# A change to a kernel

A Trainium2 kernel in Tile. Each change is traced through the code before it is run; then its result is given, and at the end why.

## The inputs

From the reference program:

~~~python
D_MODEL = 1024
BATCH = 1
SEQ = 1024
DEPTH = 2
N_MIXERS = 2
RMS_EPS = 1e-6
ROPE_THETA = 10000.0
Q_BLOCK = 128
MAX_POS_OFFSET = 4096
DA_HEADS = 8
DA_QK_DIM = 64
DA_V_DIM = 2 * DA_QK_DIM
DA_WIDTH = DA_HEADS * DA_V_DIM
MLA_HEADS = 8
MLA_Q_LORA = 384
MLA_KV_LORA = 256
MLA_NOPE = 128
MLA_ROPE = 64
MLA_V = 128
MLA_WIDTH = MLA_HEADS * MLA_V
MLA_IN = MLA_Q_LORA + MLA_KV_LORA + MLA_ROPE + MLA_WIDTH
kernel_name = "hybrid_diffattn_mla_adaln_encoder"
_drawn_inputs = setup_inputs
def setup_inputs(seed: int = 0) -> dict:
    key = jax.random.key(seed)
    ks = jax.random.split(key, 24)
    f32 = jnp.float32
    nrm = lambda k, shape, fan_in: jax.random.normal(k, shape, f32) * (fan_in ** -0.5)
    gain = lambda k, n: 1.0 + 0.02 * jax.random.normal(k, (n,), f32)
    D = D_MODEL
    x = jax.random.normal(ks[0], (BATCH, SEQ, D), f32)
    c = jax.random.normal(ks[1], (BATCH, D), f32)
    offs = jax.random.randint(ks[2], (BATCH, 1), 0, MAX_POS_OFFSET, dtype=jnp.int32)
    positions = offs + jnp.arange(SEQ, dtype=jnp.int32)[None, :]
    return {
        "x": x,
        "c": c,
        "positions": positions,
        "ada_w0": nrm(ks[3], (D, 3 * D), D),
        "ada_b0": 0.02 * jax.random.normal(ks[4], (3 * D,), f32),
        "norm_g0": gain(ks[5], D),
        "w_in0": nrm(ks[6], (D, 4 * DA_WIDTH), D),
        "lam_q1": 0.1 * jax.random.normal(ks[7], (DA_QK_DIM,), f32),
        "lam_k1": 0.1 * jax.random.normal(ks[8], (DA_QK_DIM,), f32),
        "lam_q2": 0.1 * jax.random.normal(ks[9], (DA_QK_DIM,), f32),
        "lam_k2": 0.1 * jax.random.normal(ks[10], (DA_QK_DIM,), f32),
        "subln_g": gain(ks[11], DA_V_DIM),
        "w_out0": nrm(ks[12], (DA_WIDTH, D), DA_WIDTH),
        "ada_w1": nrm(ks[13], (D, 3 * D), D),
        "ada_b1": 0.02 * jax.random.normal(ks[14], (3 * D,), f32),
        "norm_g1": gain(ks[15], D),
        "w_in1": nrm(ks[16], (D, MLA_IN), D),
        "q_a_norm_g": gain(ks[17], MLA_Q_LORA),
        "w_q_b": nrm(ks[18], (MLA_Q_LORA, MLA_HEADS * (MLA_NOPE + MLA_ROPE)), MLA_Q_LORA),
        "kv_a_norm_g": gain(ks[19], MLA_KV_LORA),
        "w_kv_b": nrm(ks[20], (MLA_KV_LORA, MLA_HEADS * (MLA_NOPE + MLA_V)), MLA_KV_LORA),
        "w_out1": nrm(ks[21], (MLA_WIDTH, D), MLA_WIDTH),
        "final_norm_g": gain(ks[22], D),
    }
def setup_inputs(seed=0):
    import zlib
    import numpy as np
    out = dict(_drawn_inputs(seed))
    spreads = {}
    factors = {'ada_b0': 2.765,
     'norm_g0': 6.017,
     'lam_q1': 200.0,
     'lam_k1': 64.0,
     'lam_q2': 8.0,
     'lam_k2': 8.0,
     'subln_g': 6.983,
     'ada_b1': 4.924,
     'norm_g1': 8.0,
     'q_a_norm_g': 8.0,
     'kv_a_norm_g': 8.0,
     'final_norm_g': 19.962}
    for name, (base, spread) in spreads.items():
        noise = np.random.default_rng([zlib.crc32(name.encode()), seed]).standard_normal(out[name].shape)
        drawn = base * np.exp(spread * noise) if base else spread * noise
        out[name] = __import__('jax').numpy.asarray(drawn.astype(out[name].dtype))
    for name, factor in factors.items():
        out[name] = (out[name] * factor).astype(out[name].dtype)
    return out
~~~

## The kernel

This version passes the check below. Parts that the changes do not touch are left out, as marked.

~~~python
import math
from contextlib import ExitStack
import numpy as np
import concourse.bass as bass
import concourse.tile as tile
from concourse import mybir
from concourse._compat import with_exitstack
from concourse.masks import make_identity
F32 = mybir.dt.float32
F32R = mybir.dt.float32r
I32 = mybir.dt.int32
BF16 = mybir.dt.bfloat16
AF = mybir.ActivationFunctionType
ALU = mybir.AluOpType
AX = mybir.AxisListType
PSUM = bass.MemoryType.PSUM
DRAM = bass.MemoryType.DRAM
P = 128
D = 1024
T = 1024
NT = T // P
KT = D // P
HF = 512
NH = 8
QL = 384
KVL = 256
EPS = 1e-6
_W = [("c", KT), ("norm_g0", KT), ("ada_bsh0", KT), ("ada_bsc0", KT), ("norm_g1", KT), ("ada_bsh1", KT),
      ("ada_bsc1", KT), ("subln_g", 1), ("q_a_norm_g", 3), ("kv_a_norm_g", 2), ("inv", 1)]
VEC, NVEC = {}, 0
# ... lines 31 to 33 left out
DEF = 7
DEF1 = 0
FILL0 = ((1, 1, 1, 1, 1, 1), (1, 1, 1, 1, 1, 1))
PIN0 = ""
PIN7 = 1
FILL1 = ((1, 0, 1, 0), (0, 1, 0, 0)) * 4
PIN1 = ""
SPL1 = 2
Z_PRE = 8
PRE0 = (0,0,0,0,0,1,2,3)
PRE1 = (0, 0, 0, 0, 0, 1, 2, 2)
OW0 = (3, 3)
OP0 = (6, 4)
OW1 = (2, 4)
OP1 = (12, 4)
LAST = [((0, 1, 2, 3),), ((0, 1), (2,), (3,))]
Z_LAST = 2
G_WAIT = 4
ADA_B = 5
X1_AT = 6
WQ_AT = 6
TAB_AT = 8
H_ACT = ()
SQ = 0
HL_V = (0,)
SKEW1 = 3
X_ACT0 = (0, 2)
X_ACT1 = ()
ADA_FIRST = True
FIN_LAG = 1
SKEW = 2
# ... lines 65 to 67 left out
def f32v(ap):
    return ap.bitcast(F32)
@with_exitstack
def trunk(ctx: ExitStack, tc: tile.TileContext, A, out):
# ... lines 72 to 74 left out
        def __init__(self, eng, letter):
            self.eng, self.letter = eng, letter
        def __getattr__(self, name):
            op = getattr(self.eng, name)
            def call(*args, **kw):
                ins = op(*args, **kw)
                if self.letter in pinned:
                    tc.keep_in_program_order(ins)
                return ins
            return call
    SP = nc.sync
    PE, V, S, G = Eng(nc.tensor, "p"), Eng(nc.vector, "v"), Eng(nc.scalar, "s"), Eng(nc.gpsimd, "g")
    def pool(stack, name, bufs=1, side="left", space=None):
        kw = dict(name=name, bufs=bufs, reuse_waits="tile")
        if space is not None:
            kw["space"] = space
            if space == DRAM:
                kw.pop("reuse_waits")
        else:
            kw["side"] = side
        return stack.enter_context(tc.tile_pool(**kw))
    const = pool(ctx, "const")
    sm = pool(ctx, "sm", bufs=4)
    pst = ExitStack()
    ps = None
    NB = {}
    psa = pool(ctx, "psacc", bufs=1, space=PSUM)
    turn = 0
    def psum(name, **tags):
        nonlocal ps, turn
        pst.close()
        NB.clear()
        NB.update(tags)
        turn = 0
        ps = pool(pst, name, bufs=1, space=PSUM)
    def bank(tag, name, shape=None):
        nonlocal turn
        if tag == "acc":
            turn += 1
            if (turn - 1) % (2 + NB.get("accx", 0)) < 2:
                return psa.tile([P, HF], F32, name=name, tag="acc", bufs=2)
            tag = "accx"
        return ps.tile(shape or [P, HF], F32, name=name, tag=tag, bufs=NB[tag])
    dr = pool(ctx, "dr", bufs=1, space=DRAM)
    wst = pool(ctx, "wst", side="right")
    vS = [[dr.tile([4, 2, P, 2, 4, P], F32, name=f"vS{l}_{f}") for f in range(2)] for l in range(2)]
    oS = [dr.tile([NH, 2, P, HF], F32, name=f"oS{l}") for l in range(2)]
    x1S = dr.tile([NT, P, D], F32, name="x1S")
    zS = dr.tile([NH, 2, P, HF], F32, name="zS")
    gateS = [dr.tile([1, D], F32, name=f"gateS{l}") for l in range(2)]
    ident = const.tile([P, P], F32, name="ident")
    make_identity(nc, ident)
    ones = const.tile([P, P], F32, name="ones")
    V.memset(ones, 1.0)
    onesr = const.tile([P, 2], F32R, name="onesr")
    V.tensor_copy(onesr, ones[:, 0:2])
    cosT = const.tile([P, T], F32, name="cosT")
    sinT = const.tile([P, T], F32, name="sinT")
    vec = const.tile([P, NVEC], F32, name="vec")
    SP.dma_start(vec, A["vec"])
    def part(name):
        lo, n = VEC[name]
        return vec[:, lo : lo + n]
    csb = part("c")
    sc = const.tile([P, KT], F32, name="sc")
    et = sm.tile([P, KT], F32, name="et")
    S.activation(et, csb, AF.Exp, scale=-1.0)
    V.tensor_scalar(et, et, 1.0, None, op0=ALU.add)
    V.reciprocal(et, et)
    V.tensor_mul(sc, csb, et)
    mods = []
    for l in range(2):
        a_ = const.tile([P, KT], F32, name=f"moda{l}")
        b_ = const.tile([P, KT], F32, name=f"modb{l}")
        mods.append((part(f"norm_g{l}"), part(f"ada_bsh{l}"), part(f"ada_bsc{l}"), a_, b_))
    g8 = const.tile([P, 1], F32, name="g8")
    V.tensor_scalar(g8, part("subln_g"), 0.5 * (1.0 - LAM0), None, op0=ALU.mult)
    qag, kvg, inv = part("q_a_norm_g"), part("kv_a_norm_g"), part("inv")
    neglam = const.tile([P, 1], F32, name="neglam")
    def rsqrt(w, n, y=None):
        if y is None:
            y = sm.tile([P, n], F32, name="rq_y")
        t = sm.tile([P, n], F32, name="rq_t")
        V.tensor_scalar(y.bitcast(I32), w.bitcast(I32), -0.5, float(0x5F3759DF), op0=ALU.mult, op1=ALU.add)
        for _ in range(3):
            V.tensor_mul(t, w, y)
            V.scalar_tensor_tensor(out=t, in0=t, scalar=-0.5, in1=y, op0=ALU.mult, op1=ALU.mult)
            V.scalar_tensor_tensor(out=y, in0=t, scalar=1.5, in1=y, op0=ALU.add, op1=ALU.mult)
        return y
    def mm3(psum, ah, al, bh, bl, first, last):
        PE.matmul(psum, ah, bh, start=first, stop=False)
        PE.matmul(psum, ah, bl, start=False, stop=False)
        PE.matmul(psum, al, bh, start=False, stop=last)
    def load_strip(srcs, nks, wp=None, pair_of=None):
        hi, lo = [], []
        for src, nk in zip(srcs, nks):
            raw = wst.tile([P, HF], F32, name="wraw", tag="wraw", bufs=2)
            SP.dma_start(raw[:, : nk * P], src)
            n = nk * P
            if pair_of:
                h_, l_ = pair_of()
            else:
                h_ = (wp or wst).tile([P, HF], F32R, name="wh", tag="whl", bufs=4 if wp else 6)
                l_ = (wp or wst).tile([P, HF], F32R, name="wl", tag="whl", bufs=4 if wp else 6)
# ... lines 179 to 185 left out
    def strip_half(w, rhs, half):
        hi, lo = w
        acc = bank("acc", "acc")
        n = len(hi)
        for k in range(n):
            rh, rl = rhs[k][half]
            mm3(acc, hi[k], lo[k], rh, rl, k == 0, k == n - 1)
        return acc
    def gen_half(w, rhs, half, consume):
        hi, lo = w
        n = len(hi)
        for k in range(n):
            if k == 0:
                acc = bank("acc", "acc")
            rh, rl = rhs[k][half]
            mm3(acc, hi[k], lo[k], rh, rl, k == 0, k == n - 1)
            if k == n - 1:
                consume(acc)
            yield
    def gen_strips(items, w=None):
        w = w or items[0][0]()
        for i, (_, rhs, consume) in enumerate(items):
            nxt = None
            for half in range(2):
                if half == 1 and i + 1 < len(items):
                    nxt = items[i + 1][0]()
                yield from gen_half(w, rhs, half, lambda acc, half=half, consume=consume: consume(acc, half))
            w = nxt
    class Side:
        def __init__(self):
            self.q = []
        def add(self, *entries):
            self.q += entries
        def tick(self):
            if self.q:
                t = self.q.pop(0)
                if t:
                    t()
        def flush(self):
            while self.q:
                self.tick()
    side, side_n = Side(), Side()
    class Stream:
        def __init__(self, gen):
            self.gen = gen
            self.count = 0
        def step(self, n):
            for _ in range(n):
                if next(self.gen, self) is self:
                    return
                self.count += 1
                side.tick()
                side_n.tick()
    def rope(rp, acc, half, scale):
        cs = slice(half * HF, half * HF + HF)
        raw = rp.tile([P, HF], F32, name="rp_raw", tag="rp", bufs=6)
        sw = rp.tile([P, HF], F32, name="rp_sw", tag="rp", bufs=6)
        r = rp.tile([P, HF], F32, name="rp_r", tag="rp", bufs=6)
        if scale == 1.0:
            S.copy(raw, acc)
        else:
            S.mul(raw, acc, scale)
        for q in range(4):
            SP.dma_start(sw[q * 32 : q * 32 + 32], raw[(q ^ 1) * 32 : (q ^ 1) * 32 + 32])
        G.tensor_mul(r, raw, cosT[:, cs])
        G.tensor_mul(sw, sw, sinT[:, cs])
        def fin():
            V.tensor_add(r, r, sw)
            return r
        return fin
    def stack_k(t, r):
        V.tensor_copy(t[0:64, 0, :], r[0:64])
        V.tensor_copy(t[64:128, 1, :], r[64:128])
        G.tensor_sub(t[64:128, 0, :], r[0:64], f32v(t[0:64, 0, :]))
        G.tensor_sub(t[0:64, 1, :], r[64:128], f32v(t[64:128, 1, :]))
    def stack_q(qa, qb, r):
        V.tensor_copy(qa[0:64, 0, :], r[0:64])
        V.tensor_copy(qa[64:128, 1, :], r[64:128])
        G.tensor_sub(qb[0:64, 0, :], r[0:64], f32v(qa[0:64, 0, :]))
        G.tensor_sub(qb[64:128, 1, :], r[64:128], f32v(qa[64:128, 1, :]))
        for t in (qa, qb):
            SP.dma_start(f32v(t[64:128, 0, :]), f32v(t[0:64, 0, :]))
            SP.dma_start(f32v(t[0:64, 1, :]), f32v(t[64:128, 1, :]))
    def store_v(l, sp, acc, tt, fh):
        hi = sp.tile([P, HF], F32R, name="v_h", tag="vst", bufs=4)
        lo = sp.tile([P, HF], F32R, name="v_l", tag="vst", bufs=4)
        S.copy(hi, acc)
        V.tensor_sub(lo, acc, f32v(hi))
        th, tl = tt // 4, tt % 4
        for hl, t in ((0, hi), (1, lo)):
            SP.dma_start(
                vS[l][fh][:, th, :, hl, tl, :].rearrange("h p d -> p h d"),
                f32v(t).rearrange("p (h d) -> p h d", h=4),
            )
    def load_v(vp, l, h):
        vt = []
        for th in range(2):
            t = vp.tile([P, 2, 4, P], F32R, name="vt", tag="vt", bufs=3)
            SP.dma_start(f32v(t), vS[l][h // 4][h % 4, th])
            vt.append(t)
        return vt
    def transpose_p(p, pth, ptl, t, kh):
        tr = bank("tr", "tr", [P, 4, P])
        for j in range(4):
            kt = kh * 4 + j
            PE.transpose(tr[:, j, :], p[:, kt * P : (kt + 1) * P], ident)
        dst = slice(t * P, (t + 1) * P)
        S.copy(pth[kh][:, :, dst], tr)
        V.tensor_sub(ptl[kh][:, :, dst], tr, f32v(pth[kh][:, :, dst]))
    def pv(o_, vt, pth, ptl, kh):
        for j in range(4):
            mm3(o_, vt[kh][:, 0, j, :], vt[kh][:, 1, j, :], pth[kh][:, j, :], ptl[kh][:, j, :], kh + j == 0, kh * 4 + j == NT - 1)
    def alloc_pt(ap_):
        pth = [ap_.tile([P, 4, 2 * P], F32R, name="pth", tag="pt", bufs=6) for _ in range(2)]
        ptl = [ap_.tile([P, 4, 2 * P], F32R, name="ptl", tag="pt", bufs=6) for _ in range(2)]
        return pth, ptl
    def softmax_part(ap_, s_ps, zs):
        nm = sm.tile([P, 1], F32, name="nm")
        V.reduce_max(nm, s_ps, axis=AX.X, negate=True)
        e = ap_.tile([P, T], F32, name="e", tag="e", bufs=3)
        S.activation(e, s_ps, AF.Exp, bias=nm, scale=1.0, accum_out=zs)
        return e
    def bcast_rows(sp, y, tag, bufs):
        d_ = dr.tile([HF], F32, name="bc_d", tag="bcd", bufs=4)
        SP.dma_start(d_.rearrange("(p t) -> p t", p=P), y)
        b = sp.tile([P, HF], F32, name="bc_s", tag=tag, bufs=bufs)
        SP.dma_start(b, d_[None, :].to_broadcast([P, HF]))
        return b.rearrange("p (q t) -> p t q", t=4)
    def t3(ap_):
        return ap_.rearrange("p (t q) -> p t q", t=4)
    def mod_load(j, mp):
        wh = []
        for f in range(2):
            w_ = mp.tile([P, 4, 2 * P], F32, name="ada", tag="ada", bufs=ADA_B)
            SP.dma_start(w_, A["ada_ss0"][j, :, 4 * f : 4 * f + 4, :])
            wh.append(w_)
        return wh
    def mod_sum(wh, mp):
        acc = mp.tile([P, 2 * P], F32, name="adacc", tag="adacc", bufs=3)
        for k in range(KT):
            w_ = wh[k // 4][:, k % 4, :]
            if k == 0:
                i = V.tensor_scalar(acc, w_, sc[:, k : k + 1], None, op0=ALU.mult)
            else:
                i = V.scalar_tensor_tensor(out=acc, in0=w_, scalar=sc[:, k : k + 1], in1=acc, op0=ALU.mult, op1=ALU.add)
        return acc, i.ins
    def mod_fin(j, acc):
        g, bsh, bsc, a_, b_ = mods[0]
        pt = bank("m", "mps")
        for s in range(2):
            PE.matmul(pt[:, s : s + 1], acc[:, s * P : (s + 1) * P], ones[:, 0:1], start=True, stop=True)
        V.tensor_add(b_[:, j : j + 1], pt[:, 0:1], bsh[:, j : j + 1])
        V.tensor_scalar(a_[:, j : j + 1], pt[:, 1:2], bsc[:, j : j + 1], 1.0, op0=ALU.add, op1=ALU.add)
        V.tensor_mul(a_[:, j : j + 1], a_[:, j : j + 1], g[:, j : j + 1])
    def mod_acc(src, mp, nb=3):
        acc = mp.tile([P, D], F32, name="gacc", tag="gacc", bufs=1)
        for k in range(KT):
            w = mp.tile([P, D], F32, name="gw", tag="mw", bufs=nb)
            SP.dma_start(w, src[k])
            if k == 0:
                V.tensor_scalar(acc, w, sc[:, 0:1], None, op0=ALU.mult)
            else:
                V.scalar_tensor_tensor(out=acc, in0=w, scalar=sc[:, k : k + 1], in1=acc, op0=ALU.mult, op1=ALU.add)
        return acc
    def gen_mods(mp):
        g, bsh, bsc, a_, b_ = mods[1]
        for src, s in ((A["ada_g0"], 2), (A["ada_ss1"][0], 0), (A["ada_ss1"][1], 1)):
            for f in range(2):
                fs = slice(f * HF, (f + 1) * HF)
                acc = mp.tile([P, HF], F32, name="macc", tag="macc", bufs=1)
                for k in range(KT):
                    w = mp.tile([P, HF], F32, name="mw", tag="mw", bufs=2)
                    SP.dma_start(w, src[k][:, fs])
                    if k == 0:
                        V.tensor_scalar(acc, w, sc[:, 0:1], None, op0=ALU.mult)
                    else:
                        V.scalar_tensor_tensor(out=acc, in0=w, scalar=sc[:, k : k + 1], in1=acc, op0=ALU.mult, op1=ALU.add)
                    yield
                pt = bank("acc", "mps1")
                if s == 2:
                    row = mp.tile([1, HF], F32, name="grow", tag="mw", bufs=2)
                    SP.dma_start(row, A["ada_bg0"][:, fs])
                    PE.matmul(pt[0:1, :], ones[:, 0:1], acc, start=True, stop=True)
                    V.tensor_add(row, pt[0:1, :], row)
                    SP.dma_start(gateS[0][:, fs], row)
                else:
                    js = slice(f * 4, f * 4 + 4)
                    for j in range(4):
                        PE.matmul(pt[:, j : j + 1], acc[:, j * P : (j + 1) * P], ones[:, 0:1], start=True, stop=True)
                    if s == 0:
                        V.tensor_add(b_[:, js], pt[:, 0:4], bsh[:, js])
                    else:
                        V.tensor_add(a_[:, js], pt[:, 0:4], bsc[:, js])
                        V.scalar_tensor_tensor(out=a_[:, js], in0=a_[:, js], scalar=1.0, in1=g[:, js], op0=ALU.add, op1=ALU.mult)
                yield
    def mod_gate(l, mp, nb=3):
        acc = mod_acc(A[f"ada_g{l}"], mp, nb)
        row = mp.tile([1, D], F32, name="grow", tag="grow", bufs=1)
        SP.dma_start(row, A[f"ada_bg{l}"])
        for f in range(2):
            pt = bank("m", "gps")
            PE.matmul(pt[0:1, :], ones[:, 0:1], acc[:, f * HF : (f + 1) * HF], start=True, stop=True)
            V.tensor_add(row[:, f * HF : (f + 1) * HF], pt[0:1, :], row[:, f * HF : (f + 1) * HF])
        SP.dma_start(gateS[l], row)
    def norm_x(ss, xs, on_act=()):
        V.tensor_scalar(ss, ss, 1.0 / D, EPS, op0=ALU.mult, op1=ALU.add)
        y = rsqrt(ss, len(xs))
        for j, x_ in enumerate(xs):
            for piece in x_:
                if j in on_act:
                    S.mul(piece, piece, y[:, j : j + 1])
                else:
                    V.tensor_scalar(piece, piece, y[:, j : j + 1], None, op0=ALU.mult)
    def h_chunk(l, xn4, k, dst, hp, on_act=False, sub=G):
# ... lines 400 to 407 left out
        tmp = hp.tile([P, n, P], F32, name="h32", tag="h32", bufs=2)
# ... lines 409 to 416 left out
    h0 = [[(Hp.tile([P, HF], F32R, name=f"h0h{k}_{f}"), Hp.tile([P, HF], F32R, name=f"h0l{k}_{f}")) for f in range(2)] for k in range(KT)]
# ... lines 418 to 423 left out
    def load_x(half):
        xs = []
        for j in range(4):
            if half == 1 and j > 1:
                xs.append([wp.tile([P, HF], F32, name="xth", tag="rp", bufs=6) for _ in range(2)])
            else:
                xs.append([p1.tile([P, D], F32, name="xt", tag="xt", bufs=6)])
            for i, x_ in enumerate(xs[j]):
                n = D // len(xs[j])
                SP.dma_start(x_, A["x"][half * 4 + j, :, i * n : i * n + n])
        return xs
    def rms_x(xs, on_act):
        ss = sm.tile([P, 4], F32, name="xss")
        for j, x_ in enumerate(xs):
            for i, piece in enumerate(x_):
                junk = p1.tile([P, D], BF16, name="junk", tag="junk", bufs=1)
                dst = ss[:, j : j + 1] if i == 0 else sm.tile([P, 1], F32, name="xs2")
                S.activation(junk[:, : piece.shape[1]], piece, AF.Square, accum_out=dst)
                if i:
                    V.tensor_add(ss[:, j : j + 1], ss[:, j : j + 1], dst)
        norm_x(ss, xs, on_act)
    def load_wv(l, k, fh, src, eng=G):
        raw = p1b.tile([P, HF], F32, name="wvr", tag="wvr", bufs=2)
        SP.dma_start(raw, src)
        h_ = p1b.tile([P, HF], F32R, name="wvh", tag="wv", bufs=16)
        l_ = p1b.tile([P, HF], F32R, name="wvl", tag="wv", bufs=16)
        S.copy(h_, raw)
        eng.tensor_sub(l_, raw, f32v(h_))
        return h_, l_
    psum("ps1", accx=3, tr=2, m=1)
    posi = p1.tile([P, 256], I32, name="posi", tag="adacc", bufs=3)
# ... lines 455 to 457 left out
    ang = p1.tile([P, 256], F32, name="ang", tag="adacc", bufs=3)
    kk = p1.tile([P, 256], F32, name="kk", tag="adacc", bufs=3)
    V.tensor_copy(ang, posi)
    V.tensor_scalar(ang, ang, inv[:, 0:1], None, op0=ALU.mult)
    MAGIC = float(1.5 * 2 ** 23)
# ... lines 463 to 465 left out
    PI = float(np.float32(3.1415925))
# ... lines 467 to 469 left out
        V.scalar_tensor_tensor(out=ang, in0=kk, scalar=-C, in1=ang, op0=ALU.mult, op1=ALU.add)
    V.tensor_scalar(ang, ang, PI, -PI, op0=ALU.min, op1=ALU.max)
    nsin = p1.tile([P, 256], F32, name="nsin", tag="h32", bufs=2)
    S.activation(kk, ang, AF.Sin, scale=0.5)
    S.activation(nsin, ang, AF.Sin, scale=-1.0)
# ... lines 475 to 477 left out
    tabS = [dr.tile([4, 32, 256], F32, name=f"tabS{i}") for i in range(3)]
    for d_, s_ in zip(tabS, (kk, nsin, ang)):
        SP.dma_start(d_.rearrange("b p t -> (b p) t"), s_)
    def load_tables():
        for g in range(4):
            for d_, s_ in ((cosT, tabS[0]), (sinT, tabS[1 + g % 2])):
                SP.dma_start(d_[g * 32 : g * 32 + 32].rearrange("p (b t) -> p b t", b=4), s_.rearrange("b p t -> p b t"))
# ... lines 485 to 488 left out
    def ada_pair():
        t = p1.tile([P, 2, HF], F32R, name="wq0", tag="ada", bufs=ADA_B)
        return t[:, 0, :], t[:, 1, :]
# ... lines 492 to 515 left out
        for tt in range(4):
# ... lines 517 to 521 left out
    for tt in range(4):
# ... lines 523 to 534 left out
    for tt in range(4):
        store_v(0, p1b, vacc[tt], 4 + tt, 0)
    def v0_tile(tt, fh, wv):
        half, tl = tt // 4, tt % 4
        acc = bank("acc", "vps")
        c_ = slice(tl * P, (tl + 1) * P)
        for k in range(KT):
            hh, hl = h0[k][half]
            mm3(acc, hh[:, c_], hl[:, c_], wv[k][0], wv[k][1], k == 0, k == KT - 1)
        store_v(0, p1b, acc, tt, fh)
    KS, QS, GZ = {}, {}, {}
    def k_done(h):
        def f(acc, half):
            fin = rope(wp, acc, half, 1.0)
            def g():
                t = a0a.tile([P, 2, HF], F32R, name="ks", tag="ks", bufs=4)
                stack_k(t, fin())
                KS.setdefault(h, [None, None])[half] = t
            side.add(*[None] * DEF, g)
        return f
    def q_done(h):
        def f(acc, half):
            fin = rope(wp, acc, half, SC0)
            def g():
                qa = a0a.tile([P, 2, HF], F32R, name="qa", tag="qs", bufs=4)
                qb = a0a.tile([P, 2, HF], F32R, name="qb", tag="qs", bufs=4)
                stack_q(qa, qb, fin())
                QS.setdefault(h, [None, None])[half] = qa, qb
            side.add(*[None] * DEF, g)
        return f
    def silu_gate(tp, acc, scale):
        th = tp.tile([P, HF], F32, name="zth", tag="rp", bufs=6)
        gz = wst.tile([P, HF], F32, name="gz", tag="gz", bufs=3)
        S.activation(th, acc, AF.Tanh, scale=0.5)
        S.mul(gz, acc, scale)
        V.scalar_tensor_tensor(out=gz, in0=th, scalar=1.0, in1=gz, op0=ALU.add, op1=ALU.mult)
        return gz
    def z_done(h):
        def f(acc, half):
            GZ.setdefault(h, [None, None])[half] = silu_gate(wp, acc, g8[:, 0:1])
        return f
    def strip0(kind, h):
        return lambda: load_strip([A["w_s0"][kind, h, f] for f in range(2)], [4, 4])
# ... lines 578 to 592 left out
    lam4 = p1b.tile([P, 4, 64], F32, name="lam4", tag="lam", bufs=1)
    SP.dma_start(lam4, A["lam"].to_broadcast([P, 4, 64]))
    lp = sm.tile([P, 2], F32, name="lp")
# ... lines 596 to 599 left out
    V.tensor_sub(neglam, lp[:, 1:2], lp[:, 0:1])
    V.tensor_scalar(neglam, neglam, -LAM0, None, op0=ALU.add)
    side.flush()
    turn = 0
    stream0.step(Z_PRE)
    for tt in range(8):
        v0_tile(tt, 1, wv1)
    st1b.close()
    st2b = ExitStack()
# ... lines 609 to 611 left out
    def finish(o, y, gz, l, h, half, dst, ap_, dgs):
        if dst is None:
# ... lines 614 to 617 left out
            return
        rb = bank("m", "rb")
        for j in range(4):
            js = slice(j * P, (j + 1) * P)
            V.tensor_scalar(dgs[:, js], ident, y[:, j : j + 1], None, op0=ALU.mult)
            PE.matmul(rb[:, js], ones, dgs[:, js], start=True, stop=True)
        V.tensor_mul(o, o, rb)
# ... lines 625 to 628 left out
    def subln(o, sq, zz, half, h, dst):
        S.activation(sq, o, AF.Square)
        split = dst is None and SQ
        if split:
            sh = a0b.tile([P, HF], F32R, name="sqh", tag="osq", bufs=4)
# ... lines 634 to 636 left out
        def rest():
            pt = bank("acc" if dst is None else "tr", "ssq")
            for j in range(4):
                js = slice(j * P, (j + 1) * P)
                if split:
                    PE.matmul(pt[:, 2 * j : 2 * j + 2], sh[:, js], onesr, start=True, stop=False)
# ... lines 643 to 645 left out
            def factors():
                w = sm.tile([P, 4], F32, name="sl_w")
                fin = sm.tile([P, 4], F32, name="sl_f")
                V.scalar_tensor_tensor(out=w, in0=zz, scalar=EPS, in1=zz, op0=ALU.mult, op1=ALU.mult)
                V.scalar_tensor_tensor(out=w, in0=pt[:, 0:8:2] if split else pt[:, 0:4], scalar=1.0 / P, in1=w, op0=ALU.mult, op1=ALU.add)
                V.tensor_scalar(fin, w, 3.0e38, None, op0=ALU.is_le)
                V.tensor_scalar(w, w, 3.0e38, None, op0=ALU.min)
                y = rsqrt(w, 4)
                V.tensor_mul(y, y, fin)
                finish(o, y, GZ[h][half], 0, h, half, dst, a0b if dst is None else None, sq)
# ... lines 656 to 660 left out
    class Tail:
        def __init__(self, qp, t, e, zz, c):
            self.qp, self.t, self.e, self.zz, self.c = qp, t, e, zz, c
            self.mate = tails[1]
        def turn(self, kh):
            if kh == 0:
                self.pt = alloc_pt(self.c["pool"]) if self.t == 0 else self.mate.pt
                self.mate = None
            transpose_p(self.e, *self.pt, self.t, kh)
        def pv(self, kh):
# ... lines 671 to 673 left out
            if kh == 0:
                if qp == 0:
                    c["vt"] = load_v(c["pool"], c["l"], c["h"])
                if qp % 2 == 0:
                    c["o_"] = bank("pv", "pv")
                    c["open"](qp // 2)
            cs = slice((qp % 2) * 256, (qp % 2) * 256 + 256)
            pv(c["o_"][:, cs], c["vt"], *self.pt, kh)
            if kh == 1 and qp % 2 == 1:
                c["close"](qp // 2, c["o_"], self.zz)
    tails, hooks = [None, None], []
    def run_tails():
        prev, last = tails
        if prev:
            prev.turn(1)
            prev.pv(0)
            prev.pv(1)
        for kh in range(2):
            last.turn(kh)
        for kh in range(2):
            last.pv(kh)
        tails[:] = [None, None]
# ... lines 696 to 710 left out
    def attn0(h, fills, extra=None, late=None):
        def close(half, o_, zz):
            if late and half == 1:
                ctx_["late"] = late(o_, zz)
                return
            o = a0b.tile([P, HF], F32, name="o", tag="o", bufs=2)
            sq = a0b.tile([P, HF], F32, name="osq", tag="osq", bufs=4)
            S.copy(o, o_)
            subln(o, sq, zz, half, h, None)
        ctx_ = dict(pool=a0b, l=0, h=h, open=lambda half: None, close=close)
        for qp in range(4):
            half = qp // 2
            if qp % 2 == 0:
                zz = sm.tile([P, 4], F32, name="zz")
            for t in range(2):
                ti = (qp * 2 + t) % 4
                ql = slice(ti * P, (ti + 1) * P)
                zs = [zz[:, ti : ti + 1], sm.tile([P, 1], F32, name="z1")]
                es = []
                fl = fills(qp * 2 + t)
                def fill(i):
                    if fl[i]:
                        stream0.step(fl[i])
                def scores(c):
                    s_ps = bank("sc", "s", [P, T])
                    qa, qb = QS[h][half]
                    for src, fst in ((qa, True), (qb, False)):
                        for kc in range(2):
                            PE.matmul(s_ps[:, kc * HF : (kc + 1) * HF], src[:, c, ql], KS[h][kc][:, c, :], start=fst, stop=not fst)
                    es.append(softmax_part(a0b, s_ps, zs[c]))
# ... lines 741 to 748 left out
                V.reciprocal(z1, z1)
                V.scalar_tensor_tensor(out=z1, in0=z0, scalar=neglam[:, 0:1], in1=z1, op0=ALU.mult, op1=ALU.mult)
                V.scalar_tensor_tensor(out=e1, in0=e1, scalar=z1[:, 0:1], in1=e0, op0=ALU.mult, op1=ALU.add)
                fill(2)
                after_scores(fill, 3)
# ... lines 754 to 767 left out
    def load_ot(l, dst, src):
        hi, lo = dst
        SP.dma_start(f32v(lo), src)
        S.copy(hi, f32v(lo))
        G.tensor_sub(lo, f32v(lo), f32v(hi))
        return hi, lo
    class OutW:
        def __init__(self, l, pre, npre, nraw):
            self.l, self.pre, self.npre, self.nraw, self.late, self.nlate = l, pre, npre, nraw, None, 0
            self.gb = pre.tile([P, D], F32, name="gb", tag="gb", bufs=1)
            SP.dma_start(self.gb, gateS[l].to_broadcast([P, D]))
        def load(self, f, h, spare=False):
            early = h < self.npre
            nb = 2 * self.npre if early else self.nlate
            wpool, tag = (self.pre if early else self.late), "wo"
            if spare:
                wpool, tag, nb = wst, "whl", 6
            raw = self.pre.tile([P, HF], F32, name="wor", tag="wor", bufs=self.nraw)
            SP.dma_start(raw, A[f"w_out{self.l}"][f, h])
            hi = wpool.tile([P, HF], F32R, name="woh", tag=tag, bufs=nb)
            lo = wpool.tile([P, HF], F32R, name="wol", tag=tag, bufs=nb)
            S.copy(hi, raw)
            G.tensor_sub(lo, raw, f32v(hi))
            return hi, lo
    def mm_o(acc, OT, W, h, gi, i):
        oh, ol = OT[h][gi]
        c_ = slice(i * P, (i + 1) * P)
        mm3(acc, oh[:, c_], ol[:, c_], W[h][0], W[h][1], h == 0, h == NH - 1)
    class Pre:
        def __init__(self, OT, W0):
            self.OT, self.W0, self.accs, self.n = OT, W0, [], 0
        def step(self):
            if not self.accs:
                self.accs = [bank("acc", "oacc") for _ in range(2)]
            for i in range(2):
                mm_o(self.accs[i], self.OT, self.W0, self.n, 0, i)
            self.n += 1
    def out_proj(OT, ow, W0, pre, wpool, xpool, nlate, nx, xsrc, tile_done, group_done):
        nonlocal turn
        ow.late, ow.nlate = wpool, nlate
        for gi in range(2):
            fulls = []
            for i in range(4):
                full = xpool.tile([P, D], F32, name="xfull", tag="xfull", bufs=nx)
                SP.dma_start(full, xsrc[gi * 4 + i])
                fulls.append(full)
            for f in range(2):
                fs = slice(f * HF, (f + 1) * HF)
                first = gi == f == 0
                accs = list(pre.accs) if first else []
                if first:
                    turn = len(accs)
                accs += [bank("acc", "oacc") for _ in range(4 - len(accs))]
                W = []
                for h in range(NH):
                    W.append(W0[h] if first and h < len(W0) else ow.load(f, h))
                last = gi == 1 and f == 1
                def resid(i):
                    y = wpool.tile([P, HF], F32, name="oy", tag="oy", bufs=2)
                    V.tensor_mul(y, accs[i], ow.gb[:, fs])
                    V.tensor_add(fulls[i][:, fs], fulls[i][:, fs], y)
                    if f == 1:
                        tile_done(gi * 4 + i, fulls[i])
                if last:
                    for tiles in LAST[ow.l]:
                        for h in range(NH):
                            for i in tiles:
                                mm_o(accs[i], OT, W, h, gi, i)
                            if h % 2 or len(tiles) == 4:
                                side.tick()
                        for i in tiles:
                            resid(i)
                else:
                    for h in range(NH):
                        for i in range(2 if first and h < pre.n else 0, 4):
                            mm_o(accs[i], OT, W, h, gi, i)
                        side.tick()
                    for i in range(4):
                        resid(i)
            group_done(gi, fulls)
    def tok_norm(wpool, full):
        ss = sm.tile([P, 1], F32, name="tss")
        junk = wpool.tile([P, D], BF16, name="tjunk", tag="tjunk", bufs=1)
        S.activation(junk, full, AF.Square, accum_out=ss)
        V.tensor_scalar(ss, ss, 1.0 / D, EPS, op0=ALU.mult, op1=ALU.add)
        return rsqrt(ss, 1)
    stX, stO = ExitStack(), ExitStack()
    xp = None
    def xt2k(name):
        return xp.tile([P, HF], F32R, name=name, tag="x", bufs=16)
    def pair(pl, name):
        return pl.tile([P, HF], F32R, name=name + "h"), pl.tile([P, HF], F32R, name=name + "l")
    def extra0(i):
        nonlocal xp, ow
        if i < Z_LAST:
            return
        if i == Z_LAST:
            stream0.step(99)
# ... lines 866 to 869 left out
            xp = pool(stX, "xp", side="right")
            OT.extend([(xt2k("oth0"), xt2k("otl0")), None] for _ in range(NH))
            op = pool(stO, "OT0", side="right")
            for h in EARLY:
                OT[h][1] = pair(op, f"ot{h}_")
            o7.append(op.tile([P, HF], F32, name="o7"))
            o7.append(op.tile([P, HF], F32, name="sq7"))
            pw = pool(stO, "pw0", side="right")
            ow = OutW(0, pw, *OW0)
            ot = [lambda h=h: load_ot(0, OT[h][0], oS[0][h, 0]) for h in range(NH - 1)]
            todo.extend(pre_plan(ot, lambda h: W0.append(ow.load(0, h, h >= OW0[0])), OW0[0] + 3))
        for _ in range(-(-len(todo) // max(1, 7 - i))):
            todo.pop(0)()
        for _ in range(PRE0[i]):
            pre0.step()
    def pre_plan(ot, loadw, nw):
        plan = []
        for h in range(len(ot)):
            plan.append(ot[h])
            if h < nw:
                plan.append(lambda h=h: loadw(h))
        return plan
    EARLY = (0, 1, 2, NH - 1)
    OT, W0, o7, todo, ow = [], [], [], [], None
    pre0 = Pre(OT, W0)
    def late0(o_, zz):
        o, sq = o7
        S.copy(o, o_)
        return lambda: subln(o, sq, zz, 1, NH - 1, OT[NH - 1][1])
    tail0 = attn0(NH - 1, lambda i: FILL0[i % 2] if i < Z_LAST else (0, 0, 0, 0, 0, 0), extra0, late0)
    pinned.clear()
    load_ot(0, OT[NH - 1][0], oS[0][NH - 1, 0])
    st2b.close()
    st2a.close()
    kpp = pool(ctx, "kpp")
    KP = [kpp.tile([P, HF], F32R, name=f"kps{f}") for f in range(2)]
    psum("ps3", accx=3, tr=2, m=1)
    sth = ExitStack()
    h1p = pool(sth, "h1")
    h1 = [[pair(h1p, f"h1_{k}"), None] for k in range(KT)]
    st3x = ExitStack()
    p3x = pool(st3x, "p3x")
    st3 = ExitStack()
    p3 = pool(st3, "p3")
    for h in range(3, NH - 1):
        OT[h][1] = pair(p3, f"ot{h}_")
    ss1 = [sm.tile([P, 4], F32, name="ss1") for _ in range(2)]
    def done0(tt, full):
        SP.dma_start(x1S[tt], full)
        junk = p3.tile([P, D], BF16, name="tjunk", tag="tjunk", bufs=1)
        S.activation(junk, full, AF.Square, accum_out=ss1[tt // 4][:, tt % 4 : tt % 4 + 1])
    w4 = []
    def strip1(i, wpool=None):
        return load_strip([A["w_s1"][i, f] for f in range(2)], [4, 4], wpool)
    def group0(gi, fulls):
        fulls = [[x_] for x_ in fulls]
        norm_x(ss1[gi], fulls)
        def chunk(k):
            if gi == 1:
                h1[k][1] = xt2k("h1h"), xt2k("h1l")
            h_chunk(1, fulls, k, h1[k][gi], p3x)
        if gi == 0:
            side.add(*[None] * G_WAIT)
        side.add(*[lambda k=k: chunk(k) for k in range(KT)])
        if gi == 0:
            side.add(lambda: w4.append(strip1(0)), None, lambda: w4.append(strip1(1, h1p)))
    side.add(None, None, tail0, *[lambda h=h: load_ot(0, OT[h][1], oS[0][h, 1]) for h in range(NH - 1)])
    out_proj(OT, ow, W0, pre0, p3, p3x, *OP0, [A["x"][tt] for tt in range(NT)], done0, group0)
    st3.close()
    stO.close()
    stC = ExitStack()
    cqp = pool(stC, "cq", side="right")
    CQ = [[(cqp.tile([P, HF], F32R, name=f"cqh{k}_{f}"), cqp.tile([P, HF], F32R, name=f"cql{k}_{f}")) for f in range(2)] for k in range(3)]
    CK = [[(cqp.tile([P, HF], F32R, name=f"ckh{k}_{f}"), cqp.tile([P, HF], F32R, name=f"ckl{k}_{f}")) for f in range(2)] for k in range(2)]
# ... lines 944 to 948 left out
    def kp_half(half, acc):
        fin = rope(wp, acc, half, 1.0)
        def g():
            r = fin()
            hi = lr.tile([P, HF], F32R, name="kp_h", tag="kp_h", bufs=1)
            V.tensor_copy(hi, r)
            V.tensor_copy(KP[half][0:64], r[0:64])
            V.tensor_sub(KP[half][64:128], r[64:128], f32v(hi[64:128]))
        return g
    def lora(idx, dst, gvec, width, ws=None, first=None):
# ... lines 959 to 961 left out
        def put(i, half, acc):
            t = lr.tile([P, HF], F32, name="craw", tag="craw", bufs=6)
            S.copy(t, acc)
            craw[i][half] = t
            if i == 0:
                sums[half] = lr.tile([P, HF], F32, name="csum", tag="csum", bufs=2)
                S.activation(sums[half], acc, AF.Square)
            else:
                s2 = lr.tile([P, HF], F32, name="csq", tag="csq", bufs=1)
                S.activation(s2, acc, AF.Square)
                V.tensor_add(sums[half], sums[half], s2)
        for i, si in enumerate(idx):
            w = strip1(si) if i or ws is None else ws
            for half in range(2):
                if (i, half) == (0, 0) and first:
# ... lines 977 to 979 left out
        for half in range(2):
            pt = bank("tr", "cps", [P, 4, P])
            for j in range(4):
                PE.matmul(pt[:, 0, j : j + 1], sums[half][:, j * P : (j + 1) * P], ones[:, 0:1], start=True, stop=True)
            wv = sm.tile([P, 4], F32, name="c_w")
            V.tensor_scalar(wv, pt[:, 0, 0:4], 1.0 / width, EPS, op0=ALU.mult, op1=ALU.add)
            y = rsqrt(wv, 4)
            rb = bcast_rows(lr, y, "cbc", 1)
            for i in range(n):
                t = craw[i][half]
                V.scalar_tensor_tensor(out=t3(t), in0=t3(t), scalar=gvec[:, i : i + 1], in1=rb, op0=ALU.mult, op1=ALU.mult)
                hi, lo = dst[i][half]
                S.copy(hi, t)
                G.tensor_sub(lo, t, f32v(hi))
    def first_halves(put):
        g0 = kp_half(0, strip_half(w4[0], h1, 0))
        for _ in gen_half(w4[1], h1, 0, put):
            side.tick()
        side.flush()
        st3x.close()
        g0()
        kp_half(1, strip_half(w4[0], h1, 1))()
# ... lines 1002 to 1012 left out
    for fh in range(2):
        for k in range(2):
            raw = p4.tile([P, HF], F32, name="wvr", tag="wvr", bufs=2)
            SP.dma_start(raw, A["w_v1"][k, fh])
            h_ = p4.tile([P, HF], F32R, name="wvh", tag="wv1", bufs=4)
            l_ = p4.tile([P, HF], F32R, name="wvl", tag="wv1", bufs=4)
            V.tensor_copy(h_, raw)
            G.tensor_sub(l_, raw, f32v(h_))
            wk[k][fh] = (h_, l_)
        for tt in range(NT):
            acc = bank("acc", "vps")
            c_ = slice((tt % 4) * P, (tt % 4 + 1) * P)
            for k in range(2):
                ch, cl = CK[k][tt // 4]
                mm3(acc, ch[:, c_], cl[:, c_], wk[k][fh][0], wk[k][fh][1], k == 0, k == 1)
            store_v(1, p4, acc, tt, fh)
    st4.close()
    sth.close()
    st5 = ExitStack()
    ap = pool(st5, "attn1")
    KN, QN, QP = {}, {}, {}
    def kn_done(h):
        def f(acc, half):
            hi, lo = xt2k("kn_h"), xt2k("kn_l")
            S.copy(hi, acc)
            V.tensor_sub(lo, acc, f32v(hi))
            KN.setdefault(h, [None, None])[half] = (hi, lo)
        return f
    def qn_done(h):
        def f(acc, half):
            hi, lo = xt2k("qn_h"), xt2k("qn_l")
            S.mul(hi, acc, SC1)
            V.scalar_tensor_tensor(out=lo, in0=acc, scalar=SC1, in1=f32v(hi), op0=ALU.mult, op1=ALU.subtract)
            QN.setdefault(h, [None, None])[half] = (hi, lo)
        return f
    def qp_done(h):
        def f(acc, half):
            fin = rope(wp, acc, half, SC1)
            def g():
                qa = ap.tile([P, 2, HF], F32R, name="qpa", tag="qps", bufs=4)
                qb = ap.tile([P, 2, HF], F32R, name="qpb", tag="qps", bufs=4)
                stack_q(qa, qb, fin())
                QP.setdefault(h, [None, None])[half] = qa, qb
            side.add(*[None] * DEF1, g)
        return f
    def strip_l1(name, i, nk):
        return lambda: load_strip([A[name][i]], [nk])
# ... lines 1060 to 1068 left out
    def attn1(h, fills, extra=None, late=None):
        c = h % 2
        def open_(half):
            ctx_["gz"] = wst.tile([P, HF], F32, name="gz1", tag="gz", bufs=3)
            SP.dma_start(ctx_["gz"], zS[h, half])
        def close(half, o_, zz):
            if late and half == 1:
                ctx_["late"] = late(o_, zz, ctx_["gz"])
                return
            o = ap.tile([P, HF], F32, name="o1", tag="o", bufs=2)
            S.copy(o, o_)
            V.reciprocal(zz, zz)
            finish(o, zz, ctx_["gz"], 1, h, half, None, ap, None)
        ctx_ = dict(pool=ap, l=1, h=h, open=open_, close=close)
        for qp in range(4):
            half = qp // 2
            if qp % 2 == 0:
                zz = sm.tile([P, 4], F32, name="zz1")
            for t in range(2):
                ti = (qp * 2 + t) % 4
                ql = slice(ti * P, (ti + 1) * P)
                fl = fills(qp * 2 + t)
                def fill(i):
                    if fl[i]:
                        stream1.step(fl[i])
                s_ps = bank("sc", "s1", [P, T])
                qh, qlo = QN[h][half]
                qa, qb = QP[h - c][half]
# ... lines 1097 to 1128 left out
    o7 = [op.tile([P, HF], F32, name="o17"), op.tile([P, HF], F32, name="dg17")]
    pw = pool(stO, "pw1", side="right")
    ow = OutW(1, pw, *OW1)
    W0 = []
    pre1 = Pre(OT1, W0)
    ot = [lambda h=h: load_ot(1, OT1[h][0], oS[1][h, 0]) for h in range(NH - 1)]
    todo = pre_plan(ot, lambda h: W0.append(ow.load(0, h, h >= OW1[0])), OW1[0] + 3)
    def extra1(i):
        for _ in range(-(-len(todo) // max(1, 7 - i))):
            todo.pop(0)()
        for _ in range(PRE1[i]):
            pre1.step()
    def late1(o_, zz, gz):
        o, dgs = o7
        S.copy(o, o_)
        def f():
            V.reciprocal(zz, zz)
            finish(o, zz, gz, 1, NH - 1, 1, OT1[NH - 1][1], None, dgs)
        return f
    tail1 = attn1(NH - 1, lambda i: (0, 0, 0, 0), extra1, late1)
    pinned.clear()
    load_ot(1, OT1[NH - 1][0], oS[1][NH - 1, 0])
    st5.close()
    psum("ps6", accx=5, m=1)
    st6 = ExitStack()
    p6 = pool(st6, "p6")
    for h in range(NH - 1):
        OT1[h][1] = pair(p6, f"o1b{h}")
    side.add(None, None, tail1, *[lambda h=h: load_ot(1, OT1[h][1], oS[1][h, 1]) for h in range(NH - 1)])
    fg = p6.tile([P, D], F32, name="fg")
    SP.dma_start(fg, A["final_norm_g"].to_broadcast([P, D]))
    def done1(tt, full):
        y = tok_norm(p6, full)
        V.scalar_tensor_tensor(out=full, in0=full, scalar=y[:, 0:1], in1=fg, op0=ALU.mult, op1=ALU.mult)
        SP.dma_start(out[tt], full)
    out_proj(OT1, ow, W0, pre1, p6, p6, *OP1, [x1S[tt] for tt in range(NT)], done1, lambda gi, fulls: None)
    st6.close()
    stO.close()
    stX.close()
    pst.close()
_ROPE_INV = (10000.0 ** (-np.arange(32) / 32)).astype(np.float32)
def layout(inputs):
    I = {k: np.asarray(v) for k, v in inputs.items()}
    ca = np.ascontiguousarray
    A = {}
    def cols(v, n):
        return ca(v.reshape(n, P).T)
    def strips(w, nk):
        n = w.shape[1] // P
        return ca(w.reshape(nk, P, n, P).transpose(2, 1, 0, 3)).reshape(n, P, nk * P)
    def half_strips(w):
        n = w.shape[1] // P
        return ca(w.reshape(2, 4, P, n, P).transpose(3, 0, 2, 1, 4)).reshape(n, 2, P, HF)
    def kf(w):
        nk = w.shape[0] // P
        return ca(w.reshape(nk, P, 2, HF).transpose(0, 2, 1, 3))
    A["x"] = ca(I["x"].reshape(NT, P, D))
    small = {"c": cols(I["c"].reshape(-1), KT)}
    A["pos"] = ca(np.repeat(I["positions"].reshape(4, 256), 32, axis=0))
    for l in range(2):
        w = I[f"ada_w{l}"]
        if l == 0:
            ss = w[:, : 2 * D].reshape(KT, P, 2, KT, P).transpose(3, 1, 0, 2, 4)
            A["ada_ss0"] = ca(ss).reshape(KT, P, KT, 2 * P)
        else:
            A["ada_ss1"] = ca(w[:, : 2 * D].reshape(KT, P, 2, D).transpose(2, 0, 1, 3))
# ... lines 1195 to 1209 left out
    small["inv"] = ca(np.tile(_ROPE_INV, 4).reshape(P, 1))
# ... lines 1211 to 1222 left out
def kernel(**inputs):
# ... lines 1224 to 1226 left out
    A = layout(inputs)
    arrays, aps = {}, {}
    for name, a in A.items():
        arrays[f"in_{name}"] = a
        aps[name] = nc.dram_tensor(f"in_{name}", a.shape, mybir.dt.from_np(a.dtype), kind="ExternalInput").ap()
    out = nc.dram_tensor("out_y", (NT, P, D), F32, kind="ExternalOutput").ap()
# ... lines 1233 to 1237 left out
~~~

## The check

Each version is built for the chip and then run in the instruction-level simulator with its race detector on. The run must end, and the outputs must be finite and agree with the reference within bounds. A version can fail by a data race, a semaphore race, a deadlock, NaN or inf, wrong values, a read of memory that it has not written, or a refusal by the build. The simulator fills memory that was never written with NaN and refuses most reads of bytes that still belong to an earlier tile. Tile gives a tile its slot at its first write; tiles of one tag take their slots in the order in which the code first writes them, while other ready work may be reordered; a deadlock over slots is found when the kernel is built. The race detector takes semaphore waits and drains, with what follows from them, as order. Queue order serves between TensorE's matmuls and transposes, except in the row-tile case below; on another engine it does not order a compute instruction's write after an earlier compute instruction's read, whatever the distance. It also counts as data races, when nothing orders them, two engines on one PSUM bank and 32-partition quadrant, reads included; two matmuls from different row tiles of one tiling mode into one bank and quadrant; and two Pool instructions in which different Q7 cores both read or both write the same 16 partitions, the cores being counted from each operand's start partition. A wait on an engine's compute instruction covers its earlier compute instructions. Most reads of SBUF or PSUM bytes last written under another tensor's name are refused, padding included.

## Change 1, to the kernel above

~~~diff
--- before.py
+++ after.py
@@ -46,7 +46,7 @@
 OP0 = (6, 4)
 OW1 = (2, 4)
 OP1 = (12, 4)
-LAST = [((0, 1, 2, 3),), ((0, 1), (2,), (3,))]
+LAST = [(((0, 1, 2, 3), 0, HF),), (((0, 1), 0, HF), ((2,), 0, HF), ((3,), 0, 256), ((3,), 256, HF))]
 Z_LAST = 2
 G_WAIT = 4
 ADA_B = 5
@@ -160,6 +160,13 @@
             V.tensor_mul(t, w, y)
             V.scalar_tensor_tensor(out=t, in0=t, scalar=-0.5, in1=y, op0=ALU.mult, op1=ALU.mult)
             V.scalar_tensor_tensor(out=y, in0=t, scalar=1.5, in1=y, op0=ALU.add, op1=ALU.mult)
+        return y
+    def rsqrt8k(w):
+        y, u = sm.tile([P, 1], F32, name="rq_y"), sm.tile([P, 1], F32, name="rq_t")
+        V.tensor_scalar(y.bitcast(I32), w.bitcast(I32), -0.5, float(0x5F3759DF), op0=ALU.mult, op1=ALU.add)
+        for c in (3.0, 12.0, 768.0):
+            V.tensor_scalar(u, w, y[:, 0:1], y[:, 0:1], op0=ALU.mult, op1=ALU.mult)
+            V.scalar_tensor_tensor(out=y, in0=u, scalar=-c, in1=y, op0=ALU.add, op1=ALU.mult)
         return y
     def mm3(psum, ah, al, bh, bl, first, last):
         PE.matmul(psum, ah, bh, start=first, stop=False)
@@ -789,10 +796,10 @@
             S.copy(hi, raw)
             G.tensor_sub(lo, raw, f32v(hi))
             return hi, lo
-    def mm_o(acc, OT, W, h, gi, i):
+    def mm_o(acc, OT, W, h, gi, i, n=slice(0, HF)):
         oh, ol = OT[h][gi]
         c_ = slice(i * P, (i + 1) * P)
-        mm3(acc, oh[:, c_], ol[:, c_], W[h][0], W[h][1], h == 0, h == NH - 1)
+        mm3(acc[:, n], oh[:, c_], ol[:, c_], W[h][0][:, n], W[h][1][:, n], h == 0, h == NH - 1)
     class Pre:
         def __init__(self, OT, W0):
             self.OT, self.W0, self.accs, self.n = OT, W0, [], 0
@@ -822,21 +829,24 @@
                 for h in range(NH):
                     W.append(W0[h] if first and h < len(W0) else ow.load(f, h))
                 last = gi == 1 and f == 1
-                def resid(i):
+                def resid(i, a=0, b=HF, acc=None):
                     y = wpool.tile([P, HF], F32, name="oy", tag="oy", bufs=2)
-                    V.tensor_mul(y, accs[i], ow.gb[:, fs])
-                    V.tensor_add(fulls[i][:, fs], fulls[i][:, fs], y)
-                    if f == 1:
-                        tile_done(gi * 4 + i, fulls[i])
+                    cs = slice(f * HF + a, f * HF + b)
+                    V.tensor_mul(y[:, a:b], (acc or accs[i])[:, a:b], ow.gb[:, cs])
+                    V.tensor_add(fulls[i][:, cs], fulls[i][:, cs], y[:, a:b])
+                    tile_done(gi * 4 + i, fulls[i], cs.start, cs.stop)
                 if last:
-                    for tiles in LAST[ow.l]:
+                    for tiles, a, b in LAST[ow.l]:
+                        part = None
+                        if a:
+                            part = bank("acc", "oaccb")
                         for h in range(NH):
                             for i in tiles:
-                                mm_o(accs[i], OT, W, h, gi, i)
+                                mm_o(part or accs[i], OT, W, h, gi, i, slice(a, b))
                             if h % 2 or len(tiles) == 4:
                                 side.tick()
                         for i in tiles:
-                            resid(i)
+                            resid(i, a, b, part)
                 else:
                     for h in range(NH):
                         for i in range(2 if first and h < pre.n else 0, 4):
@@ -845,12 +855,6 @@
                     for i in range(4):
                         resid(i)
             group_done(gi, fulls)
-    def tok_norm(wpool, full):
-        ss = sm.tile([P, 1], F32, name="tss")
-        junk = wpool.tile([P, D], BF16, name="tjunk", tag="tjunk", bufs=1)
-        S.activation(junk, full, AF.Square, accum_out=ss)
-        V.tensor_scalar(ss, ss, 1.0 / D, EPS, op0=ALU.mult, op1=ALU.add)
-        return rsqrt(ss, 1)
     stX, stO = ExitStack(), ExitStack()
     xp = None
     def xt2k(name):
@@ -914,7 +918,9 @@
     for h in range(3, NH - 1):
         OT[h][1] = pair(p3, f"ot{h}_")
     ss1 = [sm.tile([P, 4], F32, name="ss1") for _ in range(2)]
-    def done0(tt, full):
+    def done0(tt, full, a, b):
+        if b < D:
+            return
         SP.dma_start(x1S[tt], full)
         junk = p3.tile([P, D], BF16, name="tjunk", tag="tjunk", bufs=1)
         S.activation(junk, full, AF.Square, accum_out=ss1[tt // 4][:, tt % 4 : tt % 4 + 1])
@@ -1157,10 +1163,24 @@
     side.add(None, None, tail1, *[lambda h=h: load_ot(1, OT1[h][1], oS[1][h, 1]) for h in range(NH - 1)])
     fg = p6.tile([P, D], F32, name="fg")
     SP.dma_start(fg, A["final_norm_g"].to_broadcast([P, D]))
-    def done1(tt, full):
-        y = tok_norm(p6, full)
-        V.scalar_tensor_tensor(out=full, in0=full, scalar=y[:, 0:1], in1=fg, op0=ALU.mult, op1=ALU.mult)
-        SP.dma_start(out[tt], full)
+    G.tensor_scalar(fg, fg, -1.0 / 8192, None, op0=ALU.mult)
+    w_ = [p6.tile([P, 1], F32, name=f"tw{tt}") for tt in range(NT)]
+    def done1(tt, full, a, b):
+        ss = sm.tile([P, 1], F32, name="tss")
+        junk = p6.tile([P, HF], BF16, name="tjunk", tag="tjunk", bufs=1)
+        S.activation(junk[:, : b - a], full[:, a:b], AF.Square, accum_out=ss)
+        w = w_[tt]
+        if a == 0:
+            V.tensor_scalar(w, ss, 1.0 / D, EPS, op0=ALU.mult, op1=ALU.add)
+            G.tensor_mul(full[:, a:b], full[:, a:b], fg[:, a:b])
+        else:
+            V.scalar_tensor_tensor(out=w, in0=ss, scalar=1.0 / D, in1=w, op0=ALU.mult, op1=ALU.add)
+        if b == D:
+            y = rsqrt8k(w)[:, 0:1]
+            V.scalar_tensor_tensor(out=full[:, HF:], in0=full[:, HF:], scalar=y, in1=fg[:, HF:], op0=ALU.mult, op1=ALU.mult)
+            S.mul(full[:, :HF], full[:, :HF], y)
+            SP.dma_start(out[tt][:, HF:], full[:, HF:])
+            SP.dma_start(out[tt][:, :HF], full[:, :HF])
     out_proj(OT1, ow, W0, pre1, p6, p6, *OP1, [x1S[tt] for tt in range(NT)], done1, lambda gi, fulls: None)
     st6.close()
     stO.close()
~~~

### Trace

1. The hunks in order.
 - `LAST` now holds (tiles, a, b) triples. Layer 1's last tile is split at column 256.
 - `rsqrt8k` is new: `sm` tiles `rq_y` and `rq_t`, [P,1].
 - `mm_o` gains a column slice `n` on the accumulator and both W operands.
 - `resid` gains `a, b, acc`. It works on column slices of `y`, the PSUM bank, `ow.gb` and `fulls`, and it calls `tile_done` for both values of f. The last loop can take one extra bank, `oaccb`.
 - `tok_norm` is removed.
 - `done0` gains `a, b` and an early return.
 - `done1` is rewritten: `fg` is prescaled on `G`, eight [P,1] tiles `tw0..tw7` are added, `tjunk` is halved, there is one partial sum per piece, and two output DMAs per tile.

2. Algebra of `rsqrt8k`. The usual Newton step is y' = -0.5·y·(w·y² - 3).
 - c=3: u = w·y², and (u-3)·y = -2·y1.
 - c=12: u = 4·w·y1², and (u-12)·(-2·y1) = -8·y1·(w·y1²-3) = 16·y2.
 - c=768: u = 256·w·y2², and (u-768)·16·y2 = 4096·y2·(w·y2²-3) = -8192·y3.

 `fg` carries -1/8192, an exact power of two, so the product is y3·g with the right sign. The number of iterations and the seed constant match `rsqrt`. With u near 256, the subtraction gives about -512, so there is no harmful cancellation.

3. Operands of `rsqrt8k`. `V.tensor_scalar(u, w, y[:, 0:1], y[:, 0:1], ...)` takes two pointer scalars. The Trainium skill's page on VectorE says that two [P,1] scalars of one instruction must share a dtype; both are the same F32 view. All tiles start at partition 0, so no two inputs start in different quadrants. `y` is written through its I32 view by the seed line before it is read, and `u` is written before the next line reads it. The read-after-write pairs on one engine run through tiles, so Tile places their waits.

4. Column slices in `mm_o`. The default is `slice(0, HF)`, so `Pre.step` and the ordinary groups compute as before. In layer 0, `LAST[0]` is one entry with tiles (0,1,2,3), a=0, b=512: `part` stays None and the ticks still run at every h because `len(tiles) == 4`. In layer 1 the fourth entry writes `accs[3][:, 0:256]` from `W[h][0][:, 0:256]`. The fifth writes `part[:, 256:512]` from the matching W columns. Each has its own start at h=0 and stop at h=7.

5. Could the second half's start clear bits the first half needs, or collide with Vector's read of it? The Trainium skill's PSUM page says a first matmul clears bits over the whole bank, and two engines on one bank and quadrant collide. Here `part = bank("acc", "oaccb")` is a separate tile, and a [P, HF] F32 PSUM tile fills a bank. `accs[3]` is complete by then and is only read by `resid(3, 0, 256)`. The two groups share no bank.

6. Which slot does `part` take? `psum("ps6", accx=5, m=1)` gives 2+5+1 = 8 banks, and the cycle is 7.
 - The first group sets turn=2 and takes positions 2 and 3 (accx).
 - gi=0 f=1 takes 4, 5, 6 (accx) and 0 (acc).
 - gi=1 f=0 takes 1 (acc) and 2, 3, 4 (accx).
 - gi=1 f=1 takes 5, 6 (accx) and 0, 1 (acc).
 - `part` is the next call, position 2, hence accx.

 The accx tiles number 2+3+3+2 = 10 before it, so it is the eleventh, over five slots. At most the two of gi=1 f=1 must still be live; the others are freed by `resid` calls whose inputs come earlier in the code. First-write order is tiles 0, 1, then 2, then 3, then `part`, so accx is first written in call order. No wait leads back to `part`.

7. `resid` slices. For f=1, a=256, b=512, `cs` is 768:1024 and `y[:, 256:512]` pairs with `part[:, 256:512]` and `ow.gb[:, 768:1024]`. `y` is read only over the bytes just written under its own name. `(acc or accs[i])` relies on a tile object being true; nothing printed gives it a length or truth method, so the normal Python value holds. The local `part` in `out_proj` hides the outer function `part`, and no line of `out_proj` calls that function.

8. `tile_done` is now called at f=0 too. In `done0`, f=0 gives b=512 < 1024 and returns. f=1 gives b=1024, and the store of `x1S` and the square sum run once per tile as before. Layer 0 therefore keeps its behaviour.

9. `done1` by hand.
 - tt=0, f=0: a=0, b=512. `S.activation` fills `ss` from columns 0:512; `w` = ss/D + EPS; `G.tensor_mul` scales these columns by `fg`.
 - tt=0, f=1: a=512, b=1024. `w` gains ss/D, then `rsqrt8k`, the right half on Vector and the left half on Scalar.
 - tt=7: pieces 0:512, 512:768, 768:1024. The middle call adds to `w` and stops since 768 ≠ D; the last adds and finishes.

 Every column enters the sum once and EPS once. The Square of 0:512 comes before the Pool multiply in code, so the sum uses the unscaled values, and that write-after-read is a tile dependency that Tile orders.

10. Does each output column get g exactly once? Left: full·(-g/8192) on `G`, then `S.mul` by -8192·r. Right: full·(-8192·r)·(-g/8192). Both give full·r·g. The f=1 `resid` touches only columns from 512 on, so the scaled left half is not used as a residual afterwards.

11. `G.tensor_scalar(fg, ...)` and `G.tensor_mul` read and write SBUF only. The Trainium skill forbids Pool on PSUM, not here. Both start at partition 0 over 128 partitions, so each Q7 core works on its own 16 partitions in both, and the warning about another core's partitions does not apply. `fg` is filled by its DMA before the in-place scale, and later readers depend on that write.

12. Slots and space. `tss`, `rq_y` and `rq_t` rotate over four `sm` slots. The longest holder is `rq_y`, freed by `S.mul`, which needs the `G.tensor_mul` of f=0 and nothing later. The `xfull` slots (4) for gi=1 wait on both output DMAs of gi=0, whose inputs all come earlier. `tjunk` drops from 2048 to 1024 bytes per partition, and eight [P,1] tiles stay within that saving even at 128 bytes each. The `tw{tt}` names are distinct, so they do not share a slot, and each is written at a=0 before it is read.

13. Removed block: `tok_norm` had its only printed caller in `done1`. The waits that went with its tiles went with it, and the new readers of `ss` and `w` are tile accesses with their own. `out[tt][:, HF:]` and `out[tt][:, :HF]` are disjoint DRAM ranges that together cover the tile.

14. Weighing. The lines left out of `finish`, `attn1` and `extra0` do not decide any new access. The riskiest is the split of tile 3 into two PSUM groups, closed by `part = bank("acc", "oaccb")` with a free accx slot; next is the in-place left half, closed by the tile dependencies and by the f=1 `resid` writing only columns from 512. No failure follows from the traced lines, so the forecast is that the version passes.

Verdict before the run: it passes the check (chance of passing: 88 in 100).

### Result

The version passed the check.

## Why change 1 passed

A near version deadlocked:

~~~text
DeadlockException: Deadlock detected!
Tile xfull_14133 (needed by I-14134, InstDMACopy from kernel.py::819) is waiting for a slot of tag 'xfull' (without tag= or offset=, a tile's tag is its name) of pool 'p6' (bufs=4); all of that tag's slots are held by xfull_13736, xfull_13738, xfull_13740, xfull_13742.
Tile tsw_14055 (needed by I-14056, InstTensorScalarPtr from kernel.py::80) is waiting for a slot of tag 'tsw' (without tag= or offset=, a tile's tag is its name) of pool 'sm' (bufs=4); all of that tag's slots are held by tsw_13865, tsw_13874, tsw_13883, tsw_13892.
[cut]
~~~

From that version to this one:

~~~diff
--- before.py
+++ after.py
@@ -1165,16 +1165,15 @@
     SP.dma_start(fg, A["final_norm_g"].to_broadcast([P, D]))
     G.tensor_scalar(fg, fg, -1.0 / 8192, None, op0=ALU.mult)
-    w_ = {}
+    w_ = [p6.tile([P, 1], F32, name=f"tw{tt}") for tt in range(NT)]
     def done1(tt, full, a, b):
         ss = sm.tile([P, 1], F32, name="tss")
         junk = p6.tile([P, HF], BF16, name="tjunk", tag="tjunk", bufs=1)
         S.activation(junk[:, : b - a], full[:, a:b], AF.Square, accum_out=ss)
-        w = sm.tile([P, 1], F32, name="tsw")
+        w = w_[tt]
         if a == 0:
             V.tensor_scalar(w, ss, 1.0 / D, EPS, op0=ALU.mult, op1=ALU.add)
             G.tensor_mul(full[:, a:b], full[:, a:b], fg[:, a:b])
         else:
-            V.scalar_tensor_tensor(out=w, in0=ss, scalar=1.0 / D, in1=w_[tt], op0=ALU.mult, op1=ALU.add)
-        w_[tt] = w
+            V.scalar_tensor_tensor(out=w, in0=ss, scalar=1.0 / D, in1=w, op0=ALU.mult, op1=ALU.add)
         if b == D:
             y = rsqrt8k(w)[:, 0:1]
~~~

The place most easily broken is the partial sum `w`. It is written for all four tiles of a group at f=0 and read again only at f=1, so four values are live together. `w_ = [p6.tile([P, 1], F32, name=f"tw{tt}") for tt in range(NT)]` keeps this right: each name is its own tag, and the f=1 line updates `w` in place, so no new slot is needed.

The near version took `sm.tile([P, 1], F32, name="tsw")` on every call, from `sm = pool(ctx, "sm", bufs=4)`. The four f=0 calls filled the four slots, held in the message by tsw_13865, tsw_13874, tsw_13883 and tsw_13892. The first f=1 call needs a fifth slot, tsw_14055, for the output of the very instruction that reads `w_[tt]` as `in1`. The oldest slot can therefore be freed only by an instruction that is waiting for it.

The xfull wait follows from this: the first group's four tiles cannot finish, so the second group's first load finds no slot. The deciding rule comes from the code (`bufs=4`, calls at both f) and the message's slot listing. That deadlock arises at build time, so nothing reached a chip.

The trace in hindsight. Step 4 miscounts the entries of `LAST[1]`: it has four, so the third writes `accs[3][:, 0:256]` and the fourth writes `part[:, 256:512]`; there is no fifth, and the slices it names are right. The other steps hold. Step 12 decided it: "The `tw{tt}` names are distinct, so they do not share a slot". It said so in one clause and did not count the four sums live between f=0 and f=1, which is what exhausted four slots in the near version; step 14 ranked the PSUM split as riskiest instead. Recounted: accx gets 2+3+3+2 = 10 tiles before `part`, and eight tiles at 128 bytes make 1024, equal to the `tjunk` saving. Step 7 rested on a guess about the truth value of a tile in `(acc or accs[i])`. The pass also bears out the `rsqrt8k` algebra within the check's bounds, and shows that `oaccb` gets its slot without a deadlock; it does not show which slot.

To carry over. When a change carries a per-tile value from one loop over tiles to a later one, count the values of one tag live at once against that tag's slots, and check whether the instruction that reads the old value must first obtain a new slot of the same tag.
